# Weight-ring slot release moved from TensorE drains to the engines that wait on the matmul results

A Trainium2 kernel in raw Bass, reviewed for correctness before it was run.

## The reference

~~~python
import math
import jax, jax.numpy as jnp
from jax import lax
import numpy as np
D_MODEL = 1024
BATCH = 1
SEQ = 256
DEPTH = 2
DEC_BATCH = 1
DEC_SEQ = 256
PAST_LEN = 128
GRID_W = 64
Q_BLOCK = 128
HEAD_DIM = 64
EPS = 1e-6
A_HEADS = 8
A_KV_HEADS = 2
A_GROUP = A_HEADS // A_KV_HEADS
A_WIDTH = A_HEADS * HEAD_DIM
A_KV_WIDTH = A_KV_HEADS * HEAD_DIM
ROT_FREQS = HEAD_DIM // 4
ROPE_THETA = 10000.0
B_HEADS = 4
B_V_DIM = 2 * HEAD_DIM
B_QK_WIDTH = B_HEADS * 2 * HEAD_DIM
B_WIDTH = B_HEADS * B_V_DIM
N_BRANCHES = 2
IN_COLS = A_WIDTH + 2 * A_KV_WIDTH + 2 * B_QK_WIDTH + B_WIDTH + N_BRANCHES * D_MODEL
REL_BUCKETS = 32
REL_MAX_DIST = 128
N_EXPERTS = 16
N_GROUPS = 4
EXPERTS_PER_GROUP = N_EXPERTS // N_GROUPS
TOP_K = 2
D_FF_EXPERT = 512
kernel_name = 'hybrid_gqa_diffattn_grouped_moe_encoder'
def rms_norm(x, g):
    xf = x.astype(jnp.float32)
    y = xf * lax.rsqrt(jnp.mean(xf * xf, axis=-1, keepdims=True) + EPS)
    return y.astype(x.dtype) * g
def axial_rope_tables(seq_len):
    rows = seq_len // GRID_W
    row = jnp.repeat(jnp.arange(rows, dtype=jnp.float32), GRID_W)
    col = jnp.tile(jnp.arange(GRID_W, dtype=jnp.float32), rows)
    inv = ROPE_THETA ** (-jnp.arange(ROT_FREQS, dtype=jnp.float32) / ROT_FREQS)
    ang = jnp.stack([row[:, None] * inv, col[:, None] * inv], axis=1)
    return jnp.cos(ang), jnp.sin(ang)
def apply_axial_rope(x, cos, sin):
    xf = x.astype(jnp.float32).reshape(x.shape[:-1] + (2, 2, ROT_FREQS))
    x1 = xf[..., 0, :]
    x2 = xf[..., 1, :]
    out = jnp.stack([x1 * cos - x2 * sin, x2 * cos + x1 * sin], axis=-2)
    return out.reshape(x.shape).astype(x.dtype)
def rel_bucket(rel):
    nb = REL_BUCKETS // 2
    max_exact = nb // 2
    ret = jnp.where(rel > 0, nb, 0)
    n = jnp.abs(rel)
    large = max_exact + (jnp.log(jnp.maximum(n, 1).astype(jnp.float32) / max_exact)
                         / math.log(REL_MAX_DIST / max_exact) * (nb - max_exact)).astype(jnp.int32)
    large = jnp.minimum(large, nb - 1)
    return ret + jnp.where(n < max_exact, n, large)
def gqa_attention(q, k, v):
    b, kv, g, s, d = q.shape
    nblk = s // Q_BLOCK
    qb = q.reshape(b, kv, g, nblk, Q_BLOCK, d).transpose(3, 0, 1, 2, 4, 5)
    scale = d ** -0.5
    def body(qblk):
        sc = jnp.einsum('bkgqd,bksd->bkgqs', qblk, k).astype(jnp.float32) * scale
        p = jax.nn.softmax(sc, axis=-1).astype(v.dtype)
        return jnp.einsum('bkgqs,bksd->bkgqd', p, v)
    o = lax.map(body, qb)
    return o.transpose(1, 0, 4, 2, 3, 5).reshape(b, s, kv * g * d)
def diff_attention(q1, q2, k1, k2, v, lam, rel_bias):
    b, h, s, d = q1.shape
    nblk = s // Q_BLOCK
    q1b = q1.reshape(b, h, nblk, Q_BLOCK, d).transpose(2, 0, 1, 3, 4)
    q2b = q2.reshape(b, h, nblk, Q_BLOCK, d).transpose(2, 0, 1, 3, 4)
    kpos = jnp.arange(s)
    scale = d ** -0.5
    def body(args):
        i, a1, a2 = args
        qpos = i * Q_BLOCK + jnp.arange(Q_BLOCK)
        bias = rel_bias[rel_bucket(kpos[None, :] - qpos[:, None])]
        bias = bias.transpose(2, 0, 1).astype(jnp.float32)
        s1 = jnp.einsum('bhqd,bhsd->bhqs', a1, k1).astype(jnp.float32) * scale + bias
        s2 = jnp.einsum('bhqd,bhsd->bhqs', a2, k2).astype(jnp.float32) * scale + bias
        p = jax.nn.softmax(s1, axis=-1) - lam * jax.nn.softmax(s2, axis=-1)
        return jnp.einsum('bhqs,bhsv->bhqv', p.astype(v.dtype), v)
    o = lax.map(body, (jnp.arange(nblk), q1b, q2b))
    return o.transpose(1, 0, 3, 2, 4).reshape(b, s, h, v.shape[-1])
def grouped_moe(h, w_router, router_bias, w_gate, w_up, w_down):
    b, s, dm = h.shape
    t = h.reshape(-1, dm)
    scores = jax.nn.sigmoid((t @ w_router).astype(jnp.float32))
    biased = scores + router_bias.astype(jnp.float32)
    grouped = biased.reshape(-1, N_GROUPS, EXPERTS_PER_GROUP)
    group_score = lax.top_k(grouped, TOP_K)[0].sum(-1)
    sel_group = jnp.argmax(group_score, axis=-1)
    in_group = jnp.take_along_axis(grouped, sel_group[:, None, None], axis=1)[:, 0]
    _, local = lax.top_k(in_group, TOP_K)
    expert_idx = sel_group[:, None] * EXPERTS_PER_GROUP + local
    w = jnp.take_along_axis(scores, expert_idx, axis=-1)
    w = w / jnp.sum(w, axis=-1, keepdims=True)
    gate = jnp.sum(jax.nn.one_hot(expert_idx, N_EXPERTS, dtype=jnp.float32) * w[..., None], axis=1)
    gate = gate.astype(h.dtype)
    out = jnp.zeros_like(t)
    for e in range(N_EXPERTS):
        a = jax.nn.silu(t @ w_gate[e]) * (t @ w_up[e])
        out = out + gate[:, e:e + 1] * (a @ w_down[e])
    return out.reshape(b, s, dm)
def encoder_layer(x, c, layer_idx, cos, sin, w_ada, b_ada, norm_attn, norm_ffn, w_in,
                  q_norm_a, k_norm_a, lambda_q1, lambda_k1, lambda_q2, lambda_k2, subln_b,
                  rel_bias, w_branch_a, w_branch_b, w_out, w_router, router_bias,
                  w_gate, w_up, w_down):
    b, s, _ = x.shape
    mod = jax.nn.silu(c) @ w_ada + b_ada
    shift1, scale1, gate1, shift2, scale2, gate2 = [m[:, None, :] for m in jnp.split(mod, 6, axis=-1)]
    h = rms_norm(x, norm_attn) * (1 + scale1) + shift1
    proj = h @ w_in
    offs = [A_WIDTH, A_WIDTH + A_KV_WIDTH, A_WIDTH + 2 * A_KV_WIDTH,
            A_WIDTH + 2 * A_KV_WIDTH + B_QK_WIDTH, A_WIDTH + 2 * A_KV_WIDTH + 2 * B_QK_WIDTH,
            A_WIDTH + 2 * A_KV_WIDTH + 2 * B_QK_WIDTH + B_WIDTH]
    qa, ka, va, qb, kb, vb, gates = jnp.split(proj, offs, axis=-1)
    qa = apply_axial_rope(rms_norm(qa.reshape(b, s, A_HEADS, HEAD_DIM), q_norm_a).transpose(0, 2, 1, 3), cos, sin)
    ka = apply_axial_rope(rms_norm(ka.reshape(b, s, A_KV_HEADS, HEAD_DIM), k_norm_a).transpose(0, 2, 1, 3), cos, sin)
    va = va.reshape(b, s, A_KV_HEADS, HEAD_DIM).transpose(0, 2, 1, 3)
    qa = qa.reshape(b, A_KV_HEADS, A_GROUP, s, HEAD_DIM)
    ya = gqa_attention(qa, ka, va) @ w_branch_a
    lam_init = 0.8 - 0.6 * math.exp(-0.3 * layer_idx)
    lam = (jnp.exp(jnp.sum(lambda_q1.astype(jnp.float32) * lambda_k1.astype(jnp.float32)))
           - jnp.exp(jnp.sum(lambda_q2.astype(jnp.float32) * lambda_k2.astype(jnp.float32))) + lam_init)
    qb = qb.reshape(b, s, B_HEADS, 2, HEAD_DIM).transpose(0, 2, 3, 1, 4)
    kb = kb.reshape(b, s, B_HEADS, 2, HEAD_DIM).transpose(0, 2, 3, 1, 4)
    vb = vb.reshape(b, s, B_HEADS, B_V_DIM).transpose(0, 2, 1, 3)
    ob = diff_attention(qb[:, :, 0], qb[:, :, 1], kb[:, :, 0], kb[:, :, 1], vb, lam, rel_bias)
    ob = rms_norm(ob, subln_b) * (1.0 - lam_init)
    yb = ob.reshape(b, s, B_WIDTH) @ w_branch_b
    g_a, g_b = jnp.split(jax.nn.sigmoid(gates), N_BRANCHES, axis=-1)
    merged = (g_a * ya + g_b * yb) @ w_out
    x = x + gate1 * merged
    h2 = rms_norm(x, norm_ffn) * (1 + scale2) + shift2
    x = x + gate2 * grouped_moe(h2, w_router, router_bias, w_gate, w_up, w_down)
    return x
def setup_inputs(seed: int = 0) -> dict:
    key = jax.random.key(seed)
    ks = jax.random.split(key, 32)
    f32 = jnp.float32
    def nrm(k, shape, scale):
        return jax.random.normal(k, shape, f32) * scale
    return {
        'x_prompt': nrm(ks[0], (BATCH, SEQ, D_MODEL), 1.0),
        'x_sample': nrm(ks[1], (DEC_BATCH, DEC_SEQ, D_MODEL), 1.0),
        'c_prompt': nrm(ks[2], (BATCH, D_MODEL), 1.0),
        'c_sample': nrm(ks[3], (DEC_BATCH, D_MODEL), 1.0),
        'w_ada': nrm(ks[4], (DEPTH, D_MODEL, 6 * D_MODEL), 0.5 * D_MODEL ** -0.5),
        'b_ada': nrm(ks[5], (DEPTH, 6 * D_MODEL), 0.02),
        'norm_attn': 1.0 + nrm(ks[6], (DEPTH, D_MODEL), 0.02),
        'norm_ffn': 1.0 + nrm(ks[7], (DEPTH, D_MODEL), 0.02),
        'w_in': nrm(ks[8], (DEPTH, D_MODEL, IN_COLS), D_MODEL ** -0.5),
        'q_norm_a': 1.0 + nrm(ks[9], (DEPTH, HEAD_DIM), 0.02),
        'k_norm_a': 1.0 + nrm(ks[10], (DEPTH, HEAD_DIM), 0.02),
        'lambda_q1': nrm(ks[11], (DEPTH, HEAD_DIM), 0.1),
        'lambda_k1': nrm(ks[12], (DEPTH, HEAD_DIM), 0.1),
        'lambda_q2': nrm(ks[13], (DEPTH, HEAD_DIM), 0.1),
        'lambda_k2': nrm(ks[14], (DEPTH, HEAD_DIM), 0.1),
        'subln_b': 1.0 + nrm(ks[15], (DEPTH, B_V_DIM), 0.02),
        'rel_bias': nrm(ks[16], (REL_BUCKETS, B_HEADS), 0.5),
        'w_branch_a': nrm(ks[17], (DEPTH, A_WIDTH, D_MODEL), A_WIDTH ** -0.5),
        'w_branch_b': nrm(ks[18], (DEPTH, B_WIDTH, D_MODEL), B_WIDTH ** -0.5),
        'w_out': nrm(ks[19], (DEPTH, D_MODEL, D_MODEL), D_MODEL ** -0.5),
        'w_router': nrm(ks[20], (D_MODEL, N_EXPERTS), D_MODEL ** -0.5),
        'router_bias': nrm(ks[21], (N_EXPERTS,), 0.01),
        'w_gate': nrm(ks[22], (DEPTH, N_EXPERTS, D_MODEL, D_FF_EXPERT), D_MODEL ** -0.5),
        'w_up': nrm(ks[23], (DEPTH, N_EXPERTS, D_MODEL, D_FF_EXPERT), D_MODEL ** -0.5),
        'w_down': nrm(ks[24], (DEPTH, N_EXPERTS, D_FF_EXPERT, D_MODEL), D_FF_EXPERT ** -0.5),
        'final_norm': 1.0 + nrm(ks[25], (D_MODEL,), 0.02),
    }
def reference(x_prompt, x_sample, c_prompt, c_sample, w_ada, b_ada, norm_attn, norm_ffn, w_in,
              q_norm_a, k_norm_a, lambda_q1, lambda_k1, lambda_q2, lambda_k2, subln_b, rel_bias,
              w_branch_a, w_branch_b, w_out, w_router, router_bias, w_gate, w_up, w_down,
              final_norm):
    def run(x, c):
        cos, sin = axial_rope_tables(x.shape[1])
        for l in range(DEPTH):
            x = encoder_layer(x, c, l, cos, sin, w_ada[l], b_ada[l], norm_attn[l], norm_ffn[l],
                              w_in[l], q_norm_a[l], k_norm_a[l], lambda_q1[l], lambda_k1[l],
                              lambda_q2[l], lambda_k2[l], subln_b[l], rel_bias, w_branch_a[l],
                              w_branch_b[l], w_out[l], w_router, router_bias, w_gate[l],
                              w_up[l], w_down[l])
        return rms_norm(x, final_norm)
    y_prompt = run(x_prompt, c_prompt)
    y_sample = run(x_sample, c_sample)
    return (y_prompt, y_sample)
_drawn_inputs = setup_inputs
def setup_inputs(seed=0):
    import zlib
    import numpy as np
    out = dict(_drawn_inputs(seed))
    spreads = {}
    factors = {'norm_attn': 3.598,
     'q_norm_a': 8.0,
     'k_norm_a': 5.418,
     'lambda_q1': 3.363,
     'lambda_k1': 3.605,
     'lambda_q2': 3.302,
     'lambda_k2': 3.561,
     'subln_b': 3.761,
     'final_norm': 2.797}
    for name, (base, spread) in spreads.items():
        noise = np.random.default_rng([zlib.crc32(name.encode()), seed]).standard_normal(out[name].shape)
        drawn = base * np.exp(spread * noise) if base else spread * noise
        out[name] = __import__('jax').numpy.asarray(drawn.astype(out[name].dtype))
    for name, factor in factors.items():
        out[name] = (out[name] * factor).astype(out[name].dtype)
    return out
~~~

## The kernel before

This version passed the check below.

Parts that the change does not touch are left out, as marked.

~~~python
import math
from contextlib import ExitStack
import numpy as np
import concourse.bass as bass
from concourse import mybir
F32 = mybir.dt.float32
F32R = mybir.dt.float32r
I32 = mybir.dt.int32
ALU = mybir.AluOpType
ACT = mybir.ActivationFunctionType
AX = mybir.AxisListType.X
P = 128
D = 1024
KC = D // P
SEQ = 256
GROUPS = 2
TOK = SEQ * GROUPS
TT = TOK // P
DEPTH = 2
HD = 64
A_HEADS = 8
A_GROUP = 4
B_HEADS = 4
GRID_W = 64
EPS = 1e-6
SCALE = HD ** -0.5
NE = 16
NG = 4
EPG = NE // NG
FF = 512
FC = FF // P
MODS = 6
MC = MODS * KC
MAX_TILES = 2 * TOK // P + NE
TILE_ROWS = MAX_TILES * P
BUCKETS = 32
BIG = 1e30
CONST_COLS = {}
# ... lines 39 to 45 left out
CONST_W = _at
KEPT_W = CONST_COLS["bucket"][0]
RING = 6
ADA = MC * P // 512
ADA_FIRST = 2 * KC // 4
SLOT = {"ada0": 1, "ada1": 2, "ada2": 0, "ada3": 3, "qa": 1, "kva": 2, "qb": 0, "kb": 3, "vb": 1}
SLOT.update({f"ada{i}": (2, 0, 3, 1)[(i - ADA_FIRST) % 4] for i in range(ADA_FIRST, ADA)})
SLOT.update({"ga0": 2, "gb0": 0, "bra": 3, "brb": 1, "ga1": 2, "gb1": 0, "wo0": 2, "wo1": 0})
BLOCKS = list(SLOT)
TURN = {b: sum(1 for a in BLOCKS[:i] if SLOT[a] == SLOT[b]) for i, b in enumerate(BLOCKS)}
SLOT_BLOCKS = [sum(1 for b in BLOCKS if SLOT[b] == s) for s in range(RING)]
PARTS = {}
W_IN = {"qa": (0, 512), "kva": (512, 256), "qb": (768, 512), "kb": (1280, 512), "vb": (1792, 512),
        "ga0": (2304, 512), "ga1": (2816, 512), "gb0": (3328, 512), "gb1": (3840, 512)}
EXPERT_SLOTS = ((1, 2, 0), (3, 4, 5))
PARTS_BEFORE = 16
LAST_PARTS = ((12, 8, 4), (6, 2, 0))
W_GROUPS = [("qa", c) for c in range(4)] + [("kva", 0), ("kva", 1)] + [("qb", c) for c in range(4)] + \
# ... lines 64 to 66 left out
OUT_GROUPS = len(W_GROUPS) - KC
W_BUFS = 4
QKV_GROUPS = 18
# ... lines 70 to 82 left out
PAR = {"norm_attn": 0, "norm_ffn": KC, "subln": 2 * KC, "q_norm": 2 * KC + 1, "k_norm": 2 * KC + 2,
       "neg_lam": 2 * KC + 3, "b_ada": 2 * KC + 4}
PAR_W = 2 * KC + 4 + MC
# ... lines 86 to 129 left out
PAIRS = [(c, g) for g in range(GROUPS) for c in range(A_GROUP)]
B_UNITS = [(h, g) for g in range(GROUPS) for h in range(B_HEADS)]
PERIODS = len(PAIRS)
QKV_ORDER = ["qa0", "qa1", "qa2", "qa3", "ka", "va", "qb0", "turn_va", "rope0", "qb1", "rope1", "qb2", "rope2",
             "qb3", "rope3", "kb0", "rope4", "kb1", "kb2", "kb3", "vb0", "vb1", "vb2", "vb3"]
GROUP_AFTER = {group_key(n - W_BUFS): n for n in range(W_BUFS, QKV_GROUPS)}
GROUP_PERIOD = {PERIODS - 1: (0,), PERIODS: (1, 2), PERIODS + 1: (3,)}
# ... lines 137 to 159 left out
MERGE_AHEAD = 1
# ... lines 161 to 237 left out
X_BANKS = ((6, 7), (2, 3), (0, 1), (4, 5))
# ... lines 239 to 245 left out
SHIFT_ACT = (0, 2, 4, 5, 7)
SCALE_DVE = (0, 4)
def build_trunk(nc, t_in, y_prompt, y_sample):
# ... lines 249 to 253 left out
    with ctx:
        def sb(name, shape, dt=F32):
            return ctx.enter_context(nc.sbuf_tensor(name, shape, dt))
        def sem(name):
            return ctx.enter_context(nc.semaphore(name))
        h2_dram = nc.dram_tensor("rows_by_token", (TOK, D), F32, kind="Internal").ap()
        y_dram = nc.dram_tensor("y_by_choice", (2 * TOK, D), F32, kind="Internal").ap()
        rel_dram = nc.dram_tensor("bias_by_distance", (P, B_HEADS, 512), F32, kind="Internal").ap()
        with ExitStack() as under:
            ring = [under.enter_context(nc.sbuf_tensor(f"ring{s}", [P, 4096], F32)) for s in range(RING)]
            hT = under.enter_context(nc.sbuf_tensor("hT", [P, KC, TOK], F32))
# ... lines 265 to 272 left out
        with ExitStack() as under:
            zone = under.enter_context(nc.sbuf_tensor("zone", [P, 13 * 1024], F32))
# ... lines 275 to 320 left out
        with ExitStack() as under:
            tmp = under.enter_context(nc.sbuf_tensor("tmp", [P, 2, TOK], F32))
# ... lines 323 to 372 left out
        bank = [ctx.enter_context(nc.psum_tensor(f"bank{b}", [P, 512], F32)) for b in range(8)]
# ... lines 374 to 384 left out
        S = {n: sem(n) for n in names}
# ... lines 386 to 478 left out
        def _(sp):
            def load(layer, b):
                dst = ring[SLOT[b]][:, :]
                if b.startswith("ada"):
                    src = t_in["w_ada"][layer:layer + 1, :, int(b[3:]) * 512:(int(b[3:]) + 1) * 512]\
                        .rearrange("o (p k) n -> p (o k) n", k=KC)
                    dst = dst.rearrange("p (k n) -> p k n", k=KC)
                elif b in W_IN:
                    at, n = W_IN[b]
                    src = t_in["w_in"][layer:layer + 1, :, at:at + n].rearrange("o (k p) n -> p (o k) n", p=P)
                    dst = dst[:, 0:KC * n].rearrange("p (k n) -> p k n", k=KC)
                elif b == "bra":
                    src = t_in["w_branch_a"][layer:layer + 1, :, :].rearrange("o (k p) n -> p (o k) n", p=P)
                    dst = dst.rearrange("p (k n) -> p k n", k=A_GROUP)
                elif b == "brb":
                    src = t_in["w_branch_b"][layer:layer + 1, :, :].rearrange("o (k p) n -> p (o k) n", p=P)
                    dst = dst.rearrange("p (k n) -> p k n", k=B_HEADS)
                else:
# ... lines 497 to 499 left out
                    dst = dst.rearrange("p (k n) -> p k n", k=KC)
                sp.dma_start(dst, src).then_inc(landed[SLOT[b]], 16)
            def load_rows_back(pairs, layer):
                for par in range(2):
# ... lines 504 to 512 left out
            for layer in range(DEPTH):
# ... lines 514 to 516 left out
                for b in BLOCKS:
                    if not TURN[b]:
                        par = 0 if SLOT[b] in EXPERT_SLOTS[0] else 1
                        left = LAST_PARTS[par][EXPERT_SLOTS[par].index(SLOT[b])]
                        sp.wait_ge(part_used, before * 12 + PARTS_BEFORE - left)
                        nc.sync.sem_inc(sp_passed, 1)
                    if b == "qa" and layer:
                        load_rows_back(before, layer)
                    if TURN[b]:
                        sp.wait_ge(used[SLOT[b]], layer * SLOT_BLOCKS[SLOT[b]] + TURN[b])
                    load(layer, b)
                for k, (name, s) in enumerate(zip(("w_gate", "w_up", "w_down"), EXPERT_SLOTS[0])):
                    sp.wait_ge(used[s], layer * SLOT_BLOCKS[s] + SLOT_BLOCKS[s])
                    sp.dma_start(ring[s][:, :].rearrange("p (k n) -> p k n", k=(KC, KC, FC)[k]),
                                 t_in[name][layer:layer + 1, 0, :, :].rearrange("o (k p) n -> p (o k) n", p=P))\
# ... lines 532 to 538 left out
                s = EXPERT_SLOTS[1][0]
                sp.wait_ge(used[s], layer * SLOT_BLOCKS[s] + SLOT_BLOCKS[s])
                load_weights(0, slice(1, 2), 1)
                load_weights(1, slice(1, 2), 1)
# ... lines 543 to 569 left out
            sp.wait_ge(stored, 16 * TT)
        @block.tensor
        def _(pe):
            mm = nc.tensor.matmul
            def take(use, key):
                b, n = use[key]
# ... lines 576 to 584 left out
            def in_group(key, n, first=False, before=0):
                b, c = W_GROUPS[n]
                ps = take(layer_use, key)
                pe.wait_ge(S["w_lo_ready"], n + 1)
                low = group_view(w_lo[SLOT[b]], b, c)
                for k in range(KC):
                    if first:
# ... lines 592 to 598 left out
                done(use, key, mm(ps[:, :], K("ones"), tmp[:, 0, :], start=True, stop=True))
            def ada_rows(layer, i):
                b = f"ada{i}"
                ps = take(layer_use, ("ada_rows", i))
                wait_landed(pe, layer, b)
                if layer == 0 and i == 0:
                    pe.wait_ge(silu_done, 1)
                w = ring[SLOT[b]][:, :].rearrange("p (k n) -> p k n", k=KC)
                for k in range(KC):
                    j = k % 4
                    ins = mm(ps[32 * j:32 * (j + 1), :], cs[:, k, :], w[:, k, :], start=(k < 4), stop=(k >= KC - 4))
                done(layer_use, ("ada_rows", i), ins)
                nc.tensor.drain().then_inc(used[SLOT[b]], 1)
            def ada_cols(i):
                ps = take(layer_use, ("ada_cols", i))
                pe.wait_ge(S["ada_rows"], i + 1)
                for q in range(4):
                    ins = nc.tensor.transpose(ps[:, q * P:(q + 1) * P], tmp[:, i % 2, q * P:(q + 1) * P], K("ident"))
                done(layer_use, ("ada_cols", i), ins)
            nc.tensor.sem_inc(part_used, PARTS_BEFORE)
            pe.wait_ge(in_const, 16)
            def param_rows():
                pe.wait_ge(in_rows, 16 * 6)
                for r, n in ((0, 96), (1, 38)):
                    key = f"rows{r}"
                    done(layer_use, key, nc.tensor.transpose(take(layer_use, key)[:, 0:n], rows_in[0:n, r, :],
                                                             K("ident", n)[:, 0:n]))
            def bias_by_distance():
# ... lines 627 to 637 left out
            def back(use, nth):
                for t in range(TT):
# ... lines 640 to 643 left out
                    for c in range(KC):
                        if t == 0:
                            take(use, ("back", c))
                        ins = nc.tensor.transpose(bank[c][:, t * P:(t + 1) * P], got[0][:, t, c * P:(c + 1) * P],
                                                  K("ident"))
                        if t == TT - 1:
# ... lines 650 to 656 left out
            for layer in range(DEPTH):
                layer_use = layer_uses_of[layer][0]
                if layer:
                    nc.tensor.drain().then_inc(arrived, 1)
                    pe.wait_ge(go, layer)
                for what, i in first_steps(layer):
# ... lines 663 to 665 left out
                        back_squares(layer_use, 0)
                    elif what == "rms":
                        rms_wide()
                    elif what == "params":
                        param_rows()
                    elif what == "bias":
                        bias_by_distance()
                    elif what == "ada_rows":
                        ada_rows(layer, i)
                    else:
                        ada_cols(i)
                for q in QKV_ORDER:
                    last_block = None
                    if q == "turn_va":
                        ps = take(layer_use, q)
                        pe.wait_ge(S["vaT_ready"], 1)
                        for t in range(TT):
                            ins = nc.tensor.transpose(ps[:, t * P:(t + 1) * P], vaT[:, t * P:(t + 1) * P], K("ident"))
                        done(layer_use, q, ins)
                    elif q.startswith("rope"):
                        r = int(q[4:])
                        src = qaT[:, r, :] if r < 4 else kaT
                        pe.wait_ge(S["rope_in"], r + 1)
                        ps = take(layer_use, ("rot", r))
                        done(layer_use, ("rot", r), mm(ps[:, :], K("rot"), src, start=True, stop=True))
                        ps = take(layer_use, ("headsq", r))
                        done(layer_use, ("headsq", r), mm(ps[:, :], K("bd64"), head_squares[:, r, :],
                                                          start=True, stop=True))
                    elif q.startswith("vb"):
                        t = int(q[2:])
                        low = w_lo[SLOT["vb"]][:, :].rearrange("p (k n) -> p k n", k=KC)
                        ps = take(layer_use, q)
                        pe.wait_ge(S["w_lo_ready"], QKV_GROUPS)
                        for k in range(KC):
                            tok = slice(t * P, (t + 1) * P)
                            ins = mm3(ps[:, :].rearrange("p (b n) -> p b n", b=W_BUFS), x_hi[:, k, tok], x_lo[:, k, tok],
                                      w_hi[:, :, k, :], low[:, k, :].rearrange("p (b n) -> p b n", b=W_BUFS),
                                      k == 0, k == KC - 1)
                        done(layer_use, q, ins)
                        last_block = "vb" if t == TT - 1 else None
                    else:
                        n = group_no("kva", ("ka", "va").index(q)) if q in ("ka", "va") else group_no(q[:2], int(q[2:]))
                        in_group(q, n, first=(n == 0))
                        b = W_GROUPS[n][0]
                        last_block = b if W_GROUPS[n + 1][0] != b else None
                    if last_block:
                        nc.tensor.drain().then_inc(used[SLOT[last_block]], 1)
                pe.wait_ge(S["rope_done"], 7)
                pe.wait_ge(S["v_ready"], 1)
                def pair_scores(k):
                    c, g = PAIRS[k]
                    ps = [take(layer_use, ("pair_scores", k, h)) for h in range(2)]
                    for t in range(2):
                        for h in range(2):
                            part_ = slice(h * HD, (h + 1) * HD)
                            ins = mm(ps[h][:, t * SEQ:(t + 1) * SEQ],
                                     qaT[part_, c, g * SEQ + t * P:g * SEQ + (t + 1) * P],
                                     (kaT if c // 2 == h else ka_turned)[part_, g * SEQ:(g + 1) * SEQ],
                                     start=True, stop=True)
# ... lines 725 to 739 left out
                def turn(k, slot):
                    ps = take(layer_use, ("turn", k, slot))
                    pe.wait_ge(S[("prob_a0", "prob_a1", "prob_b")[slot]], k + 1)
                    for t in range(2):
                        for s in range(2):
                            ins = nc.tensor.transpose(ps[:, s * SEQ + t * P:s * SEQ + (t + 1) * P],
                                                      probs[:, slot, 0, t, s * P:(s + 1) * P], K("ident"))
                    done(layer_use, ("turn", k, slot), ins)
# ... lines 748 to 757 left out
                def values_b(k):
# ... lines 759 to 761 left out
                    for t in range(2):
                        for s in range(2):
                            ins = mm(ps[:, t * P:(t + 1) * P], pT[2][:, s, t * P:(t + 1) * P],
                                     vb[:, 2 * g + s, c * P:(c + 1) * P], start=(s == 0), stop=(s == 1))
                    done(layer_use, ("values_b", k), ins)
                for p in range(PERIODS + 2):
# ... lines 768 to 778 left out
                    if p < PERIODS:
                        ada_rows(layer, ADA_FIRST + p)
                br_low = {g: w_lo[SLOT["br" + g[1]]][:, :].rearrange("p (k n) -> p k n", k=4) for g in ("ga", "gb")}
                steps = list(merge_steps())
                for what, n in merge_order():
                    gate, y, j = steps[n]
                    if what == "turn_b":
                        ps = take(layer_use, ("turn_b", n))
                        pe.wait_ge(S["ob_ready"], n + 1)
                        for t in range(TT):
                            ins = nc.tensor.transpose(ps[:, t * P:(t + 1) * P], qbT[:, n, t * P:(t + 1) * P], K("ident"))
                        done(layer_use, ("turn_b", n), ins)
                        continue
                    if what == "gate":
                        b = f"{gate}{j // 4}"
                        in_group((gate, j), group_no(b, j % 4))
                        if j % 4 == 3:
                            nc.tensor.drain().then_inc(used[SLOT[b]], 1)
                        continue
                    if j == 0:
                        pe.wait_ge(S["o_lo_ready"], 4 if gate == "ga" else 8)
                    ps = take(layer_use, (y, j))
                    pe.wait_ge(S["br_lo_ready"], n + 1)
                    for k in range(4):
                        ins = mm3(ps[:, :], br_hi[:, n % 2, k, :], br_low[gate][:, k, j * P:(j + 1) * P],
                                  o_hi[gate][k], o_lo[gate][k], k == 0, k == 3)
                    done(layer_use, (y, j), ins)
                nc.tensor.drain().then_inc(used[SLOT["bra"]], 1)
                nc.tensor.drain().then_inc(used[SLOT["brb"]], 1)
                for j in range(KC):
                    b = f"wo{j // 4}"
                    in_group(("out", j), OUT_GROUPS + j, first=(j == 0), before=KC)
                    if j % 4 == 3:
                        nc.tensor.drain().then_inc(used[SLOT[b]], 1)
                sumsq(layer_use, ("sumsq", 1), 1)
                ps = take(layer_use, "router")
                for k in range(KC):
                    wait_h(pe, k)
                    ins = mm(ps[0:NE, :], w_rout[:, k, :], hT[:, k, :], start=(k == 0), stop=(k == KC - 1))
                done(layer_use, "router", ins)
                ps = take(layer_use, "scores")
                pe.wait_ge(S["logits_ready"], 1)
                for t in range(TT):
                    ins = nc.tensor.transpose(ps[:, t * NE:(t + 1) * NE], logits[:, t * P:(t + 1) * P],
                                              K("ident", NE)[:, 0:NE])
                done(layer_use, "scores", ins)
                for half in range(2):
                    for t in range(TT):
                        ps = take(layer_use, ("rows", t, half))
                        for q in range(4):
                            ins = nc.tensor.transpose(ps[:, q * P:(q + 1) * P], hT[:, 4 * half + q, t * P:(t + 1) * P],
                                                      K("ident"))
                        done(layer_use, ("rows", t, half), ins)
# ... lines 832 to 849 left out
                def turn_rows(n, par, nth):
                    pe.wait_ge(xg_landed[par], nth * 16)
                    for c in range(KC):
                        ins = nc.tensor.transpose(bank[4 + c // 4][:, (c % 4) * P:(c % 4 + 1) * P],
                                                  xg[:, par, c * P:(c + 1) * P], K("ident"))
                    ins.then_inc(xgT_done, 1)
                def turn_act(n):
                    pe.wait_ge(a_ready, n + 2)
                    for f in range(FC):
                        ins = nc.tensor.transpose(bank[6][:, f * P:(f + 1) * P], act_rows[:, f * P:(f + 1) * P], K("ident"))
                    ins.then_inc(aT_done, 1)
                def gate_or_up(k_, par, q, at, buffers=part_hi):
# ... lines 862 to 872 left out
                def down(par, q, at):
# ... lines 874 to 884 left out
                    ins.then_inc(part_used, 1)
                def gate(n, par, h, at, buffers=part_hi):
                    if h == 0:
                        pe.wait_ge(xg_hi_ready, n + 1)
# ... lines 889 to 891 left out
                def expert(p, par, last=False):
# ... lines 893 to 902 left out
                    if not ends_here:
                        gate(n + 1, 1 - par, 0, (buf[2], at + 2))
                    turn_act(n)
                    if not ends_here:
                        gate(n + 1, 1 - par, 1, (buf[3], at + 3))
                    d = 2 if ends_here else 4
                    pe.wait_ge(aT_hi_ready, n + 1)
# ... lines 910 to 912 left out
                    down(par, (buf[d + 1], 1), at + d + 1)
                gate(before * 2, 0, 0, (0, before * 12), gate_hi_first)
                gate(before * 2, 0, 1, (1, before * 12 + 1), gate_hi_first)
                with pe.Fori(0, rest) as p:
                    for par in range(2):
# ... lines 918 to 942 left out
        def _(act):
# ... lines 944 to 994 left out
            def high_part(layer, n):
                b, c = W_GROUPS[n]
                if n >= W_BUFS:
                    wait_full(act, layer_use, group_key(n - W_BUFS))
                if c == 0 or n == QKV_GROUPS - 4:
                    wait_landed(act, layer, b)
                    nc.scalar.sem_inc(passed, 1)
                nc.scalar.copy(w_hi[:, n % W_BUFS, :, :], group_view(ring[SLOT[b]], b, c)).then_inc(S["w_hi_ready"], 1)
            def weigh_first(layer):
                for t in range(TT):
# ... lines 1005 to 1019 left out
                        act.wait_ge(S["h_ready_a"], [k for k in range(KC) if k not in SCALE_DVE].index(c) + 1)
                        ins = nc.scalar.copy(x_hi[:, c, :], hT[:, c, :])
                    ins.then_inc(S["x_hi_ready"], 1)
            def norm_shift():
                for n, c in enumerate(SHIFT_ACT):
                    act.wait_ge(S["xn_ready"], KC + n + 1)
                    for g in range(GROUPS):
                        h = hT[:, c, g * SEQ:(g + 1) * SEQ]
                        ins = af(h, h, ACT.Identity, bias=mod[:, 3 * KC + c, g:g + 1], scale=mul1[:, 1, c, g:g + 1])
                    ins.then_inc(S["h_ready_a"], 1)
            def ada_copy(i):
                ps = wait_full(act, layer_use, ("ada_rows", i))
                if i >= 2:
                    wait_full(act, layer_use, ("ada_cols", i - 2))
                nc.scalar.copy(tmp[:, i % 2, :], ps[:, :]).then_inc(S["ada_rows"], 1)
                act.wait_ge(S["ada_rows"], i + 1)
                nc.scalar.sem_inc(free[layer_use[("ada_rows", i)][0]], 1)
            for layer in range(DEPTH):
                layer_use = layer_uses_of[layer][0]
                if layer:
                    nc.scalar.drain().then_inc(arrived, 1)
                    act.wait_ge(go, layer)
                    nc.scalar.sem_inc(passed, 1)
                use = layer_use
                if layer == 0:
# ... lines 1045 to 1069 left out
                        act.wait_ge(S["rope_done"], r - 1)
                    bias_, scale = (eps, 1.0 / HD) if r == 4 else (head_eps, 1.0)
                    freed(af(root[:, r % 2, :], ps[:, :], ACT.Sqrt, bias=bias_[:, 0:1], scale=scale), use, ("headsq", r))
                for q in QKV_ORDER:
                    if q.startswith("rope"):
                        head_root(int(q[4:]))
                    elif q == "va" or q[:2] == "vb":
                        pass
                    elif q[:2] == "qa" or q == "ka":
                        r = 4 if q == "ka" else int(q[2:])
                        dst = kaT if r == 4 else qaT[:, r, :]
                        ps = wait_full(act, use, q)
                        gamma = cur[:, PAR["k_norm"]:PAR["k_norm"] + 1] if r == 4 else cur[:, PAR["q_norm"]:PAR["q_norm"] + 1]
                        af(head_squares[:, r, :], ps[:, :], ACT.Square).then_inc(S["act_own"], 1)
                        roped += 1
                        af(dst, ps[:, :], ACT.Identity, scale=gamma).then_inc(S["act_own"], 1)
                        roped += 1
                        act.wait_ge(S["act_own"], roped)
                        nc.scalar.sem_inc(S["rope_in"], 1)
                        nc.scalar.sem_inc(free[use[q][0]], 1)
                    elif q[:2] in ("qb", "kb"):
                        dst = (qbT if q[:2] == "qb" else kbT)[:, int(q[2:]), :]
                        ps = wait_full(act, use, q)
                        nc.scalar.copy(dst, ps[:, :]).then_inc(S["act_own"], 1)
                        roped += 1
                        act.wait_ge(S["act_own"], roped)
                        nc.scalar.sem_inc(S["qkb_ready"], 1)
                        nc.scalar.sem_inc(free[use[q][0]], 1)
                    if q in GROUP_AFTER:
                        high_part(layer, GROUP_AFTER[q])
                steps = list(merge_steps())
                def branch_high(n):
                    gate, _, j = steps[n]
                    if n >= 2:
                        wait_full(act, use, steps[n - 2][1:])
                    if j == 0:
                        wait_landed(act, layer, "br" + gate[1])
                        nc.scalar.sem_inc(passed, 1)
                    w = ring[SLOT["br" + gate[1]]][:, :].rearrange("p (k n) -> p k n", k=4)
                    nc.scalar.copy(br_hi[:, n % 2, :, :], w[:, :, j * P:(j + 1) * P]).then_inc(S["br_hi_ready"], 1)
                own = roped
# ... lines 1111 to 1157 left out
                    for n in GROUP_PERIOD.get(p, ()):
                        high_part(layer, QKV_GROUPS + n)
                    if p == PERIODS:
                        wait_full(act, use, ("ada_cols", ADA - 1))
                        branch_high(0)
                af(ob_rms[:, 1, :], ob_rms[:, 0, :], ACT.Sqrt, bias=eps[:, 0:1], scale=1.0 / P)\
                    .then_inc(S["ob_root"], 1)
                act.wait_ge(S["oa_ready"], PERIODS)
                for c in range(4):
                    nc.scalar.copy(o_hi["ga"][c], qaT[:, c, :]).then_inc(S["o_hi_ready"], 1)
                for n, (gate, y, j) in enumerate(steps):
                    ps = wait_full(act, use, (gate, j))
                    if n >= 2:
                        b, uses = use[steps[n - 2][1:]]
                        act.wait_ge(free[b], uses + 1)
                    af(gates[:, n % 2, :], ps[:, :], ACT.Sigmoid).then_inc(S["gate_ready"], 1)
                    if 1 <= n <= 4:
                        turned = wait_full(act, use, ("turn_b", n - 1))
                        af(o_hi["gb"][n - 1], turned[:, :], ACT.Identity, scale=cur[:, PAR["subln"]:PAR["subln"] + 1])\
                            .then_inc(S["o_hi_ready"], 1)
                    act.wait_ge(S["gate_ready"], n + 1)
                    nc.scalar.sem_inc(free[use[(gate, j)][0]], 1)
                    if QKV_GROUPS + W_BUFS + n < OUT_GROUPS + W_BUFS:
                        high_part(layer, QKV_GROUPS + W_BUFS + n)
                    if n + 1 < len(steps):
# ... lines 1183 to 1188 left out
                for c in range(KC):
                    norm_square(use, "out", c, mT)
                    if OUT_GROUPS + W_BUFS + c < len(W_GROUPS):
                        high_part(layer, OUT_GROUPS + W_BUFS + c)
                norm_root(use, 1)
# ... lines 1194 to 1306 left out
        def _(dve):
# ... lines 1308 to 1366 left out
            def low_part(n):
                b, c = W_GROUPS[n]
                dve.wait_ge(S["w_hi_ready"], n + 1)
                v.tensor_tensor(group_view(w_lo[SLOT[b]], b, c), group_view(ring[SLOT[b]], b, c),
                                w_hi[:, n % W_BUFS, :, :].bitcast(F32), ALU.subtract).then_inc(S["w_lo_ready"], 1)
            def norm_scale(c):
# ... lines 1373 to 1441 left out
            for layer in range(DEPTH):
                layer_use = layer_uses_of[layer][0]
                if layer:
                    nc.vector.drain().then_inc(arrived, 1)
                    dve.wait_ge(arrived, layer * 4)
                    nums = sorted(s.num for s in layer_sems)
# ... lines 1448 to 1488 left out
                for q in QKV_ORDER:
# ... lines 1490 to 1499 left out
                        own.step(v.reciprocal(rstd[:, :], root[:, r % 2, :]))
                        dve.wait_ge(free[use[("rot", r)][0]], use[("rot", r)][1] + 1)
                        own.last()
                        own.step(v.tensor_tensor(tmp[:, 0, :], tmp[:, 0, :], tmp[:, 1, :], ALU.add))
                        own.last()
                        v.tensor_tensor(x, tmp[:, 0, :], rstd[:, :], ALU.mult).then_inc(S["rope_done"], 1)
                        dve.wait_ge(S["rope_done"], r + 1)
                        if r == 4:
                            v.tensor_copy(ka_turned[0:HD, :], kaT[HD:P, :]).then_inc(S["rope_done"], 1)
                            v.tensor_copy(ka_turned[HD:P, :], kaT[0:HD, :]).then_inc(S["rope_done"], 1)
                    elif q == "va":
                        ps = wait_full(dve, use, q)
                        own.step(v.tensor_copy(vaT, ps[:, :]))
                        own.last()
                        v.sem_inc(S["vaT_ready"], 1)
                        v.sem_inc(free[use[q][0]], 1)
                    elif q == "turn_va" or q[:2] == "vb":
                        ps = wait_full(dve, use, q)
                        dst = va.rearrange("p t d -> p (t d)") if q == "turn_va" else vb[:, int(q[2:]), :]
                        own.step(v.tensor_copy(dst, ps[:, :]))
                        own.last()
                        v.sem_inc(S["v_ready"], 1)
                        v.sem_inc(free[use[q][0]], 1)
                    if q in GROUP_AFTER:
                        low_part(GROUP_AFTER[q])
                steps = list(merge_steps())
                def branch_low(n):
                    gate, _, j = steps[n]
                    cols = slice(j * P, (j + 1) * P)
                    at = SLOT["br" + gate[1]]
                    dve.wait_ge(S["br_hi_ready"], n + 1)
                    v.tensor_tensor(w_lo[at][:, :].rearrange("p (k n) -> p k n", k=4)[:, :, cols],
# ... lines 1532 to 1555 left out
                def pair_probs(k, half):
# ... lines 1557 to 1560 left out
                    for t in range(2):
                        pr = probs[:, half, 0, t, :]
                        own.step(v.tensor_scalar(pr, pr, r[:, t:t + 1], None, ALU.mult))
                    own.last()
                    v.sem_inc(S[("prob_a0", "prob_a1")[half]], 1)
# ... lines 1566 to 1632 left out
                    v.tensor_tensor(x_lo[:, c, :], mT[:, c, :], x_hi[:, c, :].bitcast(F32), ALU.subtract)\
                        .then_inc(S["x_lo_ready"], 1)
                for n, (gate, y, j) in enumerate(steps):
                    if n + 1 < len(steps):
                        branch_low(n + 1)
                    if n + 1 == len(steps):
                        for c in range(4):
                            merged_low(c)
                    dve.wait_ge(S["gate_ready"], n + 1)
                    if 1 <= n <= 4:
                        out_low(3 + n)
                    ps = wait_full(dve, use, (y, j))
                    dst = mT[:, j, :] if y == "ya" else root[:, j % 2, :]
                    v.tensor_tensor(dst, ps[:, :], gates[:, n % 2, :], ALU.mult)\
                        .then_inc(free[use[(y, j)][0]], 1)
                    if QKV_GROUPS + W_BUFS + n < OUT_GROUPS + W_BUFS:
                        low_part(QKV_GROUPS + W_BUFS + n)
                    if y == "yb":
                        for y in ("ya", "yb"):
                            b, uses = use[(y, j)]
                            dve.wait_ge(free[b], uses + 1)
                        v.tensor_tensor(mT[:, j, :], mT[:, j, :], root[:, j % 2, :], ALU.add)\
                            .then_inc(S["m_ready"], 1)
                for c in range(4, KC):
                    merged_low(c)
                for j in range(KC):
                    add_gated(use, ("out", j), j, 0)
                    if OUT_GROUPS + W_BUFS + j < len(W_GROUPS):
                        low_part(OUT_GROUPS + W_BUFS + j)
                    if j > 0:
                        add_square(own, KC * min(layer, 1), j - 1)
                add_square(own, KC * min(layer, 1), KC - 1)
                norm_rstd(own, use, 1)
                norm_apply(own)
                earlier = pairs_until(dve, layer)
                first_gate = EXPERT_SLOTS[0][0]
                for h in range(2):
                    dve.wait_ge(part_hi_ready, earlier * 12 + h + 1)
                    cols = slice(h * 2048, (h + 1) * 2048)
# ... lines 1672 to 1738 left out
                count = sm[4]
                own.step(v.tensor_scalar(sm[5], count, float(P), None, ALU.is_gt))
                for k in (2, 3):
                    own.last()
# ... lines 1743 to 1771 left out
                slot = slots[:, :, :].rearrange("p j t -> p (j t)")
                own.step(v.tensor_scalar(slot_place[:, 1, :], slot, -float(P), None, ALU.add))
                own.last()
                for t in range(TT):
                    own.step(v.tensor_scalar(in_first[:, t, :], K("place"), slot_place[:, 1, t:t + 1], None, ALU.is_equal))
                own.last()
                for t in range(TT):
# ... lines 1779 to 1913 left out
        def _(pool):
# ... lines 1915 to 1919 left out
            for layer in range(DEPTH):
# ... lines 1921 to 1938 left out
                def scatter(par, index):
                    pool.indirect_dma_start(y_dram, bass.IndirectOffsetOnAxis(ap=index, axis=0), y_row[:, par, :],
                                            None, bounds_check=2 * TOK - 1, oob_is_err=False).then_inc(y_sent[par], 16)
                pool.wait_ge(S["index_ready"], 1)
                pool.wait_ge(h2_out, layer * (16 * TT) + 16 * TT)
# ... lines 1944 to 1978 left out
                sent(rest, 1)
                nc.gpsimd.drain().then_inc(arrived, 1)
_INS = ["x_prompt", "x_sample", "c_prompt", "c_sample", "w_ada", "b_ada", "norm_attn", "norm_ffn", "w_in", "q_norm_a",
        "k_norm_a", "lambda_q1", "lambda_k1", "lambda_q2", "lambda_k2", "subln_b", "rel_bias", "w_branch_a",
        "w_branch_b", "w_out", "w_router", "router_bias", "w_gate", "w_up", "w_down", "final_norm"]
def kernel(**inputs):
# ... lines 1985 to 1990 left out
    for name, a in given.items():
        arrays[f"in_{name}"] = a
        t_in[name] = nc.dram_tensor(f"in_{name}", a.shape, mybir.dt.from_np(a.dtype), kind="ExternalInput").ap()
    outs = [nc.dram_tensor(f"out_{i}", (1, SEQ, D), F32, kind="ExternalOutput").ap() for i in range(2)]
# ... lines 1995 to 1998 left out
~~~

## The change

The change takes the `nc.tensor.drain().then_inc(used[...])` instructions out of the tensor engine's stream, so that matmuls of one weight block run straight into the next. A ring slot is now handed back by the engine that already waits for the block's last PSUM result. ScalarE does it for the ada, qa, qb, kb and gate blocks, and VectorE for kva, vb, the branch weights and w_out. That wait proves that the last matmul has finished reading the slot, so the DMA queue may refill it.

~~~diff
--- before.py
+++ after.py
@@ -607,9 +607,8 @@
                 for k in range(KC):
                     j = k % 4
                     ins = mm(ps[32 * j:32 * (j + 1), :], cs[:, k, :], w[:, k, :], start=(k < 4), stop=(k >= KC - 4))
                 done(layer_use, ("ada_rows", i), ins)
-                nc.tensor.drain().then_inc(used[SLOT[b]], 1)
             def ada_cols(i):
                 ps = take(layer_use, ("ada_cols", i))
                 pe.wait_ge(S["ada_rows"], i + 1)
                 for q in range(4):
@@ -674,9 +673,8 @@
                         ada_rows(layer, i)
                     else:
                         ada_cols(i)
                 for q in QKV_ORDER:
-                    last_block = None
                     if q == "turn_va":
                         ps = take(layer_use, q)
                         pe.wait_ge(S["vaT_ready"], 1)
                         for t in range(TT):
@@ -701,16 +699,11 @@
                             ins = mm3(ps[:, :].rearrange("p (b n) -> p b n", b=W_BUFS), x_hi[:, k, tok], x_lo[:, k, tok],
                                       w_hi[:, :, k, :], low[:, k, :].rearrange("p (b n) -> p b n", b=W_BUFS),
                                       k == 0, k == KC - 1)
                         done(layer_use, q, ins)
-                        last_block = "vb" if t == TT - 1 else None
                     else:
                         n = group_no("kva", ("ka", "va").index(q)) if q in ("ka", "va") else group_no(q[:2], int(q[2:]))
                         in_group(q, n, first=(n == 0))
-                        b = W_GROUPS[n][0]
-                        last_block = b if W_GROUPS[n + 1][0] != b else None
-                    if last_block:
-                        nc.tensor.drain().then_inc(used[SLOT[last_block]], 1)
                 pe.wait_ge(S["rope_done"], 7)
                 pe.wait_ge(S["v_ready"], 1)
                 def pair_scores(k):
                     c, g = PAIRS[k]
@@ -802,15 +795,10 @@
                     for k in range(4):
                         ins = mm3(ps[:, :], br_hi[:, n % 2, k, :], br_low[gate][:, k, j * P:(j + 1) * P],
                                   o_hi[gate][k], o_lo[gate][k], k == 0, k == 3)
                     done(layer_use, (y, j), ins)
-                nc.tensor.drain().then_inc(used[SLOT["bra"]], 1)
-                nc.tensor.drain().then_inc(used[SLOT["brb"]], 1)
                 for j in range(KC):
-                    b = f"wo{j // 4}"
                     in_group(("out", j), OUT_GROUPS + j, first=(j == 0), before=KC)
-                    if j % 4 == 3:
-                        nc.tensor.drain().then_inc(used[SLOT[b]], 1)
                 sumsq(layer_use, ("sumsq", 1), 1)
                 ps = take(layer_use, "router")
                 for k in range(KC):
                     wait_h(pe, k)
@@ -1028,8 +1016,9 @@
                         ins = af(h, h, ACT.Identity, bias=mod[:, 3 * KC + c, g:g + 1], scale=mul1[:, 1, c, g:g + 1])
                     ins.then_inc(S["h_ready_a"], 1)
             def ada_copy(i):
                 ps = wait_full(act, layer_use, ("ada_rows", i))
+                nc.scalar.sem_inc(used[SLOT[f"ada{i}"]], 1)
                 if i >= 2:
                     wait_full(act, layer_use, ("ada_cols", i - 2))
                 nc.scalar.copy(tmp[:, i % 2, :], ps[:, :]).then_inc(S["ada_rows"], 1)
                 act.wait_ge(S["ada_rows"], i + 1)
@@ -1078,8 +1067,10 @@
                     elif q[:2] == "qa" or q == "ka":
                         r = 4 if q == "ka" else int(q[2:])
                         dst = kaT if r == 4 else qaT[:, r, :]
                         ps = wait_full(act, use, q)
+                        if q == "qa3":
+                            nc.scalar.sem_inc(used[SLOT["qa"]], 1)
                         gamma = cur[:, PAR["k_norm"]:PAR["k_norm"] + 1] if r == 4 else cur[:, PAR["q_norm"]:PAR["q_norm"] + 1]
                         af(head_squares[:, r, :], ps[:, :], ACT.Square).then_inc(S["act_own"], 1)
                         roped += 1
                         af(dst, ps[:, :], ACT.Identity, scale=gamma).then_inc(S["act_own"], 1)
@@ -1089,8 +1080,10 @@
                         nc.scalar.sem_inc(free[use[q][0]], 1)
                     elif q[:2] in ("qb", "kb"):
                         dst = (qbT if q[:2] == "qb" else kbT)[:, int(q[2:]), :]
                         ps = wait_full(act, use, q)
+                        if q[2:] == "3":
+                            nc.scalar.sem_inc(used[SLOT[q[:2]]], 1)
                         nc.scalar.copy(dst, ps[:, :]).then_inc(S["act_own"], 1)
                         roped += 1
                         act.wait_ge(S["act_own"], roped)
                         nc.scalar.sem_inc(S["qkb_ready"], 1)
@@ -1166,8 +1159,10 @@
                 for c in range(4):
                     nc.scalar.copy(o_hi["ga"][c], qaT[:, c, :]).then_inc(S["o_hi_ready"], 1)
                 for n, (gate, y, j) in enumerate(steps):
                     ps = wait_full(act, use, (gate, j))
+                    if j % 4 == 3:
+                        nc.scalar.sem_inc(used[SLOT[f"{gate}{j // 4}"]], 1)
                     if n >= 2:
                         b, uses = use[steps[n - 2][1:]]
                         act.wait_ge(free[b], uses + 1)
                     af(gates[:, n % 2, :], ps[:, :], ACT.Sigmoid).then_inc(S["gate_ready"], 1)
@@ -1508,14 +1503,17 @@
                             v.tensor_copy(ka_turned[0:HD, :], kaT[HD:P, :]).then_inc(S["rope_done"], 1)
                             v.tensor_copy(ka_turned[HD:P, :], kaT[0:HD, :]).then_inc(S["rope_done"], 1)
                     elif q == "va":
                         ps = wait_full(dve, use, q)
+                        v.sem_inc(used[SLOT["kva"]], 1)
                         own.step(v.tensor_copy(vaT, ps[:, :]))
                         own.last()
                         v.sem_inc(S["vaT_ready"], 1)
                         v.sem_inc(free[use[q][0]], 1)
                     elif q == "turn_va" or q[:2] == "vb":
                         ps = wait_full(dve, use, q)
+                        if q == f"vb{TT - 1}":
+                            v.sem_inc(used[SLOT["vb"]], 1)
                         dst = va.rearrange("p t d -> p (t d)") if q == "turn_va" else vb[:, int(q[2:]), :]
                         own.step(v.tensor_copy(dst, ps[:, :]))
                         own.last()
                         v.sem_inc(S["v_ready"], 1)
@@ -1641,8 +1639,10 @@
                     dve.wait_ge(S["gate_ready"], n + 1)
                     if 1 <= n <= 4:
                         out_low(3 + n)
                     ps = wait_full(dve, use, (y, j))
+                    if j == KC - 1:
+                        v.sem_inc(used[SLOT["br" + y[1]]], 1)
                     dst = mT[:, j, :] if y == "ya" else root[:, j % 2, :]
                     v.tensor_tensor(dst, ps[:, :], gates[:, n % 2, :], ALU.mult)\
                         .then_inc(free[use[(y, j)][0]], 1)
                     if QKV_GROUPS + W_BUFS + n < OUT_GROUPS + W_BUFS:
@@ -1655,8 +1655,11 @@
                             .then_inc(S["m_ready"], 1)
                 for c in range(4, KC):
                     merged_low(c)
                 for j in range(KC):
+                    if j % 4 == 3:
+                        wait_full(dve, use, ("out", j))
+                        v.sem_inc(used[SLOT[f"wo{j // 4}"]], 1)
                     add_gated(use, ("out", j), j, 0)
                     if OUT_GROUPS + W_BUFS + j < len(W_GROUPS):
                         low_part(OUT_GROUPS + W_BUFS + j)
                     if j > 0:
~~~

## The check

The check is the build for the chip, then a run in the instruction-level simulator with its race detector on. The run must end, and the outputs must be finite and agree with the reference within bounds. The ways it can end:

A. it passes
B. a data race: two accesses to the same memory (SBUF, PSUM or DRAM) that nothing orders, a PSUM bank conflict among them
C. a semaphore race: a wait that different increments can meet, or an increment or clear that is not ordered with a wait and can change what the wait sees
D. deadlock or hang: instructions wait on each other for ever, whether the build finds the cycle, the simulator stops, or the run times out
E. NaN or inf turns up in an output or on the way
F. wrong values: finite, but they differ from the reference by more than the check allows
G. a read of memory that was never written or still holds another tile's data, or an access out of bounds
H. the build refuses the kernel: no space, an operand or instruction that the hardware rules do not allow, or a check of the builder such as low-precision accumulation
I. the chip stops the program with an error

## The review, before the run

**Is a PSUM-full wait enough to free the slot?** Yes. The Trainium skill's TensorE page says matmuls start and complete in program order. The kernel already relies on this: `high_part` overwrites `w_hi[:, n % W_BUFS]` after only `wait_full(act, layer_use, group_key(n - W_BUFS))`. The ScalarE and VectorE reads of the ring precede the last matmul through `w_hi_ready` and `w_lo_ready`, and for the branch weights through `br_hi_ready` and `br_lo_ready`.

**One increment per block, early blocks.**
- ada0 to ada11: the drain in `ada_rows` is gone, and `ada_copy` increments once each.
- qa, qb and kb: ScalarE increments at `qa3`, `qb3` and `kb3`. kva and vb: VectorE increments at `va` and `vb3`. The `last_block` drain is gone.
- bra and brb: VectorE at `j == KC - 1`, both drains gone.
- wo0 and wo1: VectorE at j = 3 and 7, drain gone.

**Gate blocks.** ScalarE gains `nc.scalar.sem_inc(used[SLOT[f"{gate}{j // 4}"]], 1)` at `j % 4 == 3`. The tensor engine's old release sits in the `if what == "gate":` branch:
`nc.tensor.drain().then_inc(used[SLOT[b]], 1)`.
No hunk touches it. Counting from the marker "lines 768 to 778", it is line 796, and the next hunk starts at 802. The hunk offsets agree: the first three hunks remove 1 + 1 + 5 = 7 lines, and the fourth is `-802` against `+795`. So ga0, gb0, ga1 and gb1 are each released twice, by two engines.

**Slot 2 in layer 0.** Its blocks are ada1, kva, ada4, ada8, ga0, ga1, wo0. `used[2]` is 4 after ada8.
- The ga1 load waits for 5. After the last matmul of `("ga", 3)`, both the PE drain and ScalarE's `sem_inc` add 1, and nothing orders one against the other. Either can satisfy the wait.
- `used[2]` then reaches 6. That is already the threshold of the wo0 load, which should mean that ga1 has been consumed.

**Slot 0.** Its blocks are ada2, qb, ada5, ada9, gb0, gb1, wo1. `used[0]` is 4 after ada9, and gb0 takes it to 6. The gb1 load (5) and the wo1 load (6) can both pass on gb0 alone. SP then issues gb1, wo0 and wo1 almost together. Two DMAs write `ring[0]` and share `landed[0]`, and wo0 overwrites `ring[2]` while the groups of ga1 may still be in use. Wrong gate and output weights would follow. By layer 1 both counts are already two too high.

**Which comes first?** The unordered pair of increments happens at merge step n = 3, with SP waiting for 5 on `used[2]`. The overwrites need SP to pass the later gb1 wait, near n = 7. With the race detector on, the semaphore fault precedes the memory fault.

**Several engines on one `used` semaphore elsewhere.** This is safe. For ada1 (ScalarE) then kva (VectorE), the second increment follows the kva load, which follows SP's wait on the first. The same chain holds for qa/vb, vb/ada7, ada10/bra and ada11/brb.

**Deadlock.** No cycle found.
- vb's load needs `qa3`, and ScalarE reaches that before `high_part(14)`, after `kb0`.
- ga1's load needs step 3, and `high_part(26)` is at step 4.
- wo0's needs step 11, before `high_part(34)` at step 12. wo1's needs step 15, before `high_part(38)`.
- ScalarE's order around `ada_copy(0)` and `high_part(0)` is not shown, but qa is naturally used later. Extra increments can only release waits early.

**Shapes, banks, numerics.** No operand, bank or dtype changes. The added `wait_full(dve, use, ("out", j))` adds only a wait.

The least trusted place is the surviving drain in the gate branch, paired with ScalarE's new increment.

Chances: A 2%, B 20%, C 70%, D 2%, E 1%, F 3%, G 1%, H 1%, I 0%.

Forecast: C

## The result

The version failed with a semaphore race.

~~~text
SemaphoreRace: Activation (I-6383) increments semaphore 173:used2 from 5 to 6 and is not ordered after SP (I-124)'s wait for it >= 5, which can be met by PE (I-1727) (incremented it to 5) and also by this update: on hardware the wait may pass after either.
~~~

## The repair

A later version passed the same check. Against the failing version:

~~~diff
--- before.py
+++ after.py
@@ -777,22 +777,19 @@
                     gate, y, j = steps[n]
                     if what == "turn_b":
                         ps = take(layer_use, ("turn_b", n))
                         pe.wait_ge(S["ob_ready"], n + 1)
                         for t in range(TT):
                             ins = nc.tensor.transpose(ps[:, t * P:(t + 1) * P], qbT[:, n, t * P:(t + 1) * P], K("ident"))
                         done(layer_use, ("turn_b", n), ins)
                         continue
                     if what == "gate":
-                        b = f"{gate}{j // 4}"
-                        in_group((gate, j), group_no(b, j % 4))
-                        if j % 4 == 3:
-                            nc.tensor.drain().then_inc(used[SLOT[b]], 1)
+                        in_group((gate, j), group_no(f"{gate}{j // 4}", j % 4))
                         continue
                     if j == 0:
                         pe.wait_ge(S["o_lo_ready"], 4 if gate == "ga" else 8)
                     ps = take(layer_use, (y, j))
                     pe.wait_ge(S["br_lo_ready"], n + 1)
                     for k in range(4):
                         ins = mm3(ps[:, :], br_hi[:, n % 2, k, :], br_low[gate][:, k, j * P:(j + 1) * P],
                                   o_hi[gate][k], o_lo[gate][k], k == 0, k == 3)
                     done(layer_use, (y, j), ins)
~~~

## Why

**The fault.** After the change, each gate block is released twice. ScalarE gained this in its merge loop:

`if j % 4 == 3:`
`nc.scalar.sem_inc(used[SLOT[f"{gate}{j // 4}"]], 1)`

The tensor engine kept its old release in the `if what == "gate":` branch:

`nc.tensor.drain().then_inc(used[SLOT[b]], 1)`

No hunk of the change touches that branch. Every other printed drain that released a slot was removed in the change that added its replacement.

**The arithmetic.** `SLOT` puts ada1, kva, ada4, ada8, ga0, ga1 and wo0 on slot 2, in that order. The queue loads a block after `sp.wait_ge(used[SLOT[b]], layer * SLOT_BLOCKS[SLOT[b]] + TURN[b])`. In layer 0 the ga1 load therefore waits for 0 * 7 + 5 = 5. In layer 1 every such wait on this slot is for 8 or more, and the last-use waits are for 7 and 14. Of the SP waits printed, a wait for 5 on `used2` can only be ga1's in layer 0.

The first four blocks bring the semaphore to 4. ga0 then adds two, one from each engine.

**The message.** It says PE "incremented it to 5" and Activation went "from 5 to 6". PE's increment is the surviving drain and Activation's is the new `sem_inc`, both for ga0.

Each follows the last matmul of ga0's fourth group. PE reaches its drain in its own stream. ScalarE reaches its increment through `wait_full(act, use, (gate, j))`. ScalarE does not wait for the drain, and nothing holds its increment until after SP's wait. So either increment can be the one that makes the value 5, which is what the detector reports.

**Beyond the message.** The extra count also releases slots too early. The wo0 load waits for 6 on the same semaphore. That should mean ga1 is consumed, but ga0's two increments already give 6. Slot 0 holds ada2, qb, ada5, ada9, gb0, gb1 and wo1, and has the same excess. By the end of layer 0 each of the two counters stands two too high, against layer 1's thresholds of 7 + `TURN[b]`. The run stopped at the race, so these consequences were not run.

**The repair.** It deletes `if j % 4 == 3:` and the drain under it from the gate branch. That leaves one release per gate block, ScalarE's. The fifth increment of `used[2]` again comes from one engine, and the sixth must wait for ga1.

This is a cure, because the counts match the waits again. It does not merely hide the report. Removing `b = f"{gate}{j // 4}"` and inlining it in the `in_group` call only follows from the deletion and changes nothing by itself.

The repaired version passed with all the other moved releases unchanged, so those were not at fault under this check. What is not settled is which wrong result, if any, would have appeared had the run gone on.

## On a chip

Yes, by the code: the second release of a gate block lets SP load wo0 over ga1, or wo1 over gb1, while the matmuls may still need the older weights, so wrong values could follow. The DMA skill page adds that two transfers in flight on one semaphore can satisfy a wait before the first has fully landed, and gb1 and wo1 share `landed[0]`. No chip run is shown.

## The review in hindsight

The forecast was right, and so was the cause. The deciding step was to match each new increment with the drain it replaces: "The tensor engine's old release sits in the `if what == "gate":` branch". The review then confirmed from the hunk headers, 7 lines removed and `-802` against `+795`, that nothing between the hunks had been deleted.

Its count for slot 2 gave 4 after ada8 and ga1's wait for 5, which fit the message's increment to 5 and its wait for >= 5. It also chose correctly between the two symptoms: the unordered pair comes at ga0's release, before any early overwrite could be seen. No real flaw shows in the argument.

## What to carry to other kernels

When a semaphore release moves from one engine to another, list every increment of that semaphore before and after, including those in branches the diff does not show, and check one per use. A surviving old release can let a wait be met by either of two engines, and by count it can also satisfy the next wait a turn early. Hunk offsets show whether lines between hunks were really deleted.
